# A change to a kernel

A Trainium2 kernel in raw Bass. Each change is traced through the code before it is run; then its result is given, and at the end why.

## The inputs

From the reference program:

~~~python
D_MODEL = 1024
BATCH = 1
SEQ = 256
DEPTH = 1
CHUNK = 64
Q_BLOCK = 128
HEAD_DIM = 64
D_MIX = D_MODEL
SB_HEADS = 8
SB_WIDTH = SB_HEADS * HEAD_DIM
RW_WIDTH = D_MIX - SB_WIDTH
RW_HEADS = RW_WIDTH // HEAD_DIM
DECAY_LORA = 64
AAA_LORA = 64
GATE_LORA = 128
RW_PROJ = 3 * RW_WIDTH + DECAY_LORA + AAA_LORA + GATE_LORA
PROJ_WIDTH = 3 * SB_WIDTH + RW_PROJ
D_FF = 2816
FFN_HALF = 0.5
RMS_EPS = 1e-6
LNX_EPS = 64e-5
GRID_W = 64
CTX_LEN = 256
EPS = 1e-6
N_HEADS = 8
HEAD_DIM_2 = D_MODEL // 16
QK_W = N_HEADS * 2 * HEAD_DIM_2
V_W = N_HEADS * 2 * HEAD_DIM_2
ATTN_SCALE = HEAD_DIM_2 ** -0.5
ROT_FREQS = HEAD_DIM_2 // 4
ROPE_BASE = 10000.0
LAMBDA_STD = 0.1
F_GROUPS = 4
F_GROUP_DIM = D_MODEL // 8
F_W = F_GROUPS * F_GROUP_DIM
Q_OFF = 0
K_OFF = Q_OFF + QK_W
V_OFF = K_OFF + QK_W
F_OFF = V_OFF + V_W
GA_OFF = F_OFF + F_W
GF_OFF = GA_OFF + D_MODEL
PROJ_W = GF_OFF + D_MODEL
N_GROUPS = 4
EXPERTS_PER_GROUP = 4
N_EXPERTS = N_GROUPS * EXPERTS_PER_GROUP
def setup_inputs(seed=0):
    out = dict(first_inputs(seed))
    for name, value in second_inputs(seed + 1).items():
        if name != "x":
            out[name + "_2"] = value
    return out
def setup_inputs(seed=0):
    import zlib
    import numpy as np
    out = dict(_drawn_inputs(seed))
    spreads = {}
    factors = {'sb_q_norm': 3.624,
     'sb_k_norm': 3.914,
     'rw_w2': 5.597,
     'rw_a0': 3.681,
     'rw_k_k': 4.615,
     'rw_k_a': 3.308,
     'rw_ln_w': 3.91,
     'rw_ln_b': 8.0,
     'norm_ffn2': 3.319,
     'b_mod_2': 3.524,
     'norm1_g_2': 8.0,
     'norm2_g_2': 6.545,
     'lam_q1_2': 64.0,
     'lam_k1_2': 64.0,
     'lam_q2_2': 5.192,
     'lam_k2_2': 4.702,
     'subln_g_2': 8.0,
     'b_router_group_2': 8.0,
     'b_router_expert_2': 8.0,
     'final_g_2': 8.106}
    for name, (base, spread) in spreads.items():
        noise = np.random.default_rng([zlib.crc32(name.encode()), seed]).standard_normal(out[name].shape)
        drawn = base * np.exp(spread * noise) if base else spread * noise
        out[name] = __import__('jax').numpy.asarray(drawn.astype(out[name].dtype))
    for name, factor in factors.items():
        out[name] = (out[name] * factor).astype(out[name].dtype)
    return out
~~~

## The kernel

This version passes the check below. Parts that the changes do not touch are left out, as marked.

~~~python
from contextlib import ExitStack
import numpy as np
import concourse.bass as bass
from concourse import mybir
P = 128
F32 = mybir.dt.float32
F32R = mybir.dt.float32r
U32 = mybir.dt.uint32
ACT = mybir.ActivationFunctionType
ALU = mybir.AluOpType
AX_X = mybir.AxisListType.X
T = 256
TT = T // P
D = 1024
KT = D // P
# ... lines 16 to 18 left out
CH = 64
NCH = T // CH
E = 16
# ... lines 22 to 27 left out
SLOT = 2048
RING = 6
HI_RING = 3
# ... lines 31 to 109 left out
def build(nc, a, out):
    ctx = ExitStack()
    with ctx:
# ... lines 113 to 151 left out
        def S(name):
            group = base.get(name, (name, 0))[0]
            if group not in sems:
                sems[group] = ctx.enter_context(nc.semaphore(group))
            return sems[group]
        def W(name, n):
            before = base.get(name, (name, 0))[1]
            return S(name), n + before if before else n
        def sb(name, shape):
            return ctx.enter_context(nc.sbuf_tensor(name, shape, F32))
        def with_r(name, shape):
            whole = sb(name, shape)
            offset = nc.sbuf_base - 4 * int(np.prod(shape[1:]))
            return whole, nc.alloc_sbuf_tensor_at(name + "_r", shape, F32R, offset=offset)
        ring, ring_r = with_r("ring", [P, RING * SLOT])
# ... lines 167 to 169 left out
        hall, hall_r = with_r("hall", [P, 2, KT, T])
        gb = sb("gb", [P, 2, D])
        arena, arena_r = with_r("arena", [P, 27 * 1024])
        modc = sb("modc", [P, 48])
        small = sb("small", [P, 72])
        ps = ctx.enter_context(nc.psum_tensor("ps", [P, 8, 512], F32))
# ... lines 176 to 178 left out
        def V(name, i=0):
            at, _ = VEC_AT[name]
            return vec[:, at + i:at + i + 1]
        def A(blk, n=1024, off=0):
            return arena[:, blk * 1024 + off:blk * 1024 + off + n]
# ... lines 184 to 188 left out
        def slot(n):
            return ring[:, (n % RING) * SLOT:(n % RING + 1) * SLOT]
        def cols(n):
            return slot(n).rearrange("p (k n) -> p k n", k=KT)
        def rows(n):
            return slot(n).rearrange("p (k n) -> p k n", k=2)
        def hi(n):
            blocks = (15, 13, 17) if n < N_WIN2 else (15, 0, 17) if n < N_GATES else (
                (19, 0, 21) if n < N_FO else (11, 21, 6))
            return AR(blocks[n % HI_RING], SLOT)
        def lo(n):
            return ring_r[:, (n % RING) * SLOT:(n % RING + 1) * SLOT]
        def n_split(n):
            return n if n < N_WIN else n - (N_FFN2 - N_WIN)
        def hi_cols(n):
            return hi(n).rearrange("p (k n) -> p k n", k=KT)
        def lo_cols(n):
            return lo(n).rearrange("p (k n) -> p k n", k=KT)
# ... lines 207 to 216 left out
        tag_of_norm = {"f1": "n1", "f2": "n3"}
        norm_after = {"n2": "x1_done", "n3": "x2_done", "n4": "x3_done", "n5": "x4_done"}
        N_FFN1 = 0
        N_WIN = N_FFN1 + 3 * FFC
        N_WOUT = N_WIN + 13
        N_FFN2 = N_WOUT + 4
        N_WIN2 = N_FFN2 + 3 * FFC
# ... lines 224 to 227 left out
        N_EXP = N_O2 + 4
# ... lines 229 to 234 left out
        def ffn_chunks(i):
            use = [n_gate(i), n_up(i)] + ([n_down(i - 1)] if i else [])
            return [n for n in use if n + HI_RING < 3 * FFC]
# ... lines 238 to 240 left out
        wmod, wmod_2 = ([A(j, 2048).rearrange("p (k n) -> p k n", k=KT) for j in js] for js in ((0, 2), (4, 6)))
        mod_acc, mod_acc_2, ctx_acc = A(4, 4096), A(8, 2048), A(10, 2048)
        mod_prod = [A(2, 2048).rearrange("p (k n) -> p k n", k=KT)] * 2
        sg = A(19).rearrange("p (b n) -> p b n", b=2)
# ... lines 245 to 251 stand in the diff
        ubuf = A(4, 1028).rearrange("p (b f n) -> p b f n", b=2, f=2)
        ushift = A(4, 512, 1028).rearrange("p (f n) -> p f n", f=2)
# ... lines 254 to 260 left out
        ab_t, rb_t, ak_t, rk_t = (A(j).rearrange("p (i n) -> p i n", n=CH) for j in (6, 7, 8, 9))
# ... lines 262 to 267 left out
        inv_t, inv_tt, inv_x = (A(j).rearrange("p (i n) -> p i n", n=CH) for j in (23, 11, 15))
        level_a = [A(j).rearrange("p (i n) -> p i n", n=CH) for j in (20, 21)]
# ... lines 270 to 279 left out
        both_hi, both_lo = AR(23, 4096).rearrange("p (c k n) -> p c k n", c=2, k=KT), hall_r
# ... lines 281 to 293 left out
        heads_hi, heads_lo, y_mix_hi, y_mix_lo = (AR(j, 2048).rearrange("p (k n) -> p k n", k=8)
# ... lines 295 to 297 left out
        SLOTS = 64
        w_route, row_f = A(9, 160).rearrange("p (k n) -> p k n", k=KT), A(9, 1044, 160)[0:1, :]
        h_sel = A(0).rearrange("p (k n) -> p k n", k=KT)
# ... lines 301 to 313 left out
        w_gu = [a[k].rearrange("e (k p) n -> e p k n", p=P) for k in ("w_exp_gate_2", "w_exp_up_2")]
        w_dn = a["w_exp_down_2"].rearrange("e (k p) n -> e p k n", p=P)
# ... lines 316 to 320 left out
        def _(sp):
            def load(n, src, it=None, per=0):
                if n >= RING:
                    sp.wait_ge(*W("w_used", at(n - RING + 1, it, per)))
                view = slot(n).rearrange("p (k n) -> p k n", k=src.shape[1])
                sp.dma_start(view, src).then_inc(S(f"w_in_slot{n % RING}"), 16)
# ... lines 327 to 330 left out
            def ffn(n0, tag):
                def chunk(i, it=None):
                    load(n0 + n_gate(i), c256(tag + "_gate", at(i, it, 2)), it, 6)
                    load(n0 + n_up(i), c256(tag + "_up", at(i, it, 2)), it, 6)
                    if i >= 1:
                        load(n0 + n_down(i - 1), r256(tag + "_down", at(i - 1, it, 2)), it, 6)
                for i in range(FFN_PEEL):
                    chunk(i)
                with sp.Fori(0, FFN_LOOP) as it:
# ... lines 340 to 343 left out
                load(n0 + n_down(FFC - 1), r256(tag + "_down", FFC - 1))
            for t in range(TT):
                sp.dma_start(x[:, t, :], a["x"][t * P:(t + 1) * P, :]).then_inc(S(f"x_in{t}"), 16)
            ffn(N_FFN1, "ffn1")
            for j, c in enumerate([6 + c for c in RW_ORDER] + list(range(6))):
                load(N_WIN + j, c256("w_in", c))
            for c in range(4):
                load(N_WOUT + c, r256("w_out", c))
            ffn(N_FFN2, "ffn2")
            W2_ORDER = (4, 5, 6, 7, 0, 1, 2, 3) + tuple(range(8, 22))
            for j, c in enumerate(W2_ORDER):
                load(N_WIN2 + j, c256("w_in_2", c))
            for c in range(2):
                load(N_FO + c, w_four[:, :, c * 512:(c + 1) * 512])
            for c in range(4):
                load(N_AO + c, c256("w_attn_out_2", c))
            for c in range(4):
                load(N_O2 + c, r256("w_out_2", c))
            def expert_pair(e0, it):
                for e in range(2):
                    for w in range(2):
                        for c in range(2):
                            load(N_EXP + 4 * e + 2 * w + c,
                                 w_gu[w][bass.ds(e0 + e, 1), :, :, c * 256:(c + 1) * 256].squeeze(0), it, 12)
                for e in range(2):
                    for c in range(2):
                        load(N_EXP + 8 + 2 * e + c, w_dn[bass.ds(e0 + e, 1), :, 2 * c:2 * c + 2, :].squeeze(0), it, 12)
            sp.wait_ge(*W("rounds", 1))
            n_r = sp.value_load(n_rounds[0:1, 0:1].bitcast(U32), min_val=1, max_val=4)
            with sp.Fori(0, n_r) as r:
                with sp.Fori(0, E // 2) as pair:
                    expert_pair(pair * 2, r * (E // 2) + pair)
            sp.wait_ge(*W("final", 2))
            for t in range(TT):
                sp.dma_start(out[t * P:(t + 1) * P, :], xn[:, t, :]).then_inc(S("stored"), 16)
            sp.wait_ge(*W("stored", 16 * 2))
        @block.gpsimd
        def _(pool):
            def modulate(tag, places, pairs, first, vectors):
                n = len(vectors)
                def load(b, col):
                    pool.dma_start(places[b], w_cols["w_mod_2"][:, :, bass.ds(col, 256)]).then_inc(
                        S(f"wmod_in{b}_{tag}"), 16)
                def chunk(b, it, done, load_next=True):
                    before = 2 * done + b
                    for i, (prod, o) in enumerate(vectors):
                        prod = prod[b]
                        pool.wait_ge(*W("mod_prod_" + tag, it * (2 * n) + (before * n + i + 1)))
                        pool.tensor_tensor(prod[:, 0:4, :], prod[:, 0:4, :], prod[:, 4:8, :], ALU.add).then_inc(
                            S("mod_half_" + tag), 1)
                        pool.wait_ge(*W("mod_half_" + tag, it * (4 * n) + (2 * (before * n + i) + 1)))
                        pool.tensor_tensor(prod[:, 0:2, :], prod[:, 0:2, :], prod[:, 2:4, :], ALU.add).then_inc(
                            S("mod_half_" + tag), 1)
                        pool.wait_ge(*W("mod_half_" + tag, it * (4 * n) + (2 * (before * n + i) + 2)))
                        pool.tensor_tensor(o[:, bass.ds(it * 512 + (done * 512 + b * 256), 256)], prod[:, 0, :],
                                           prod[:, 1, :], ALU.add).then_inc(S("mod_kept_" + tag), 1)
                    pool.wait_ge(*W("mod_kept_" + tag, it * (2 * n) + (before + 1) * n))
                    if load_next:
                        load(b, it * 512 + (first + 512 * (done + 1) + b * 256))
                load(0, first)
                load(1, first + 256)
                with pool.Fori(0, pairs - 1) as it:
# ... lines 406 to 411 left out
            pool.wait_ge(*W("w_used", N_FFN1 + 3 * FFC))
            pool.memset(r_scan, 1.0).then_inc(S("reset_ones"), 1)
            pool.wait_ge(*W("reset_ones", 1))
            pool.memset(r_scan.rearrange("p (c n) -> p c n", n=CH)[:, :, 0:1], 0.0).then_inc(S("reset_mask"), 1)
# ... lines 416 to 419 left out
            for m in (inv_t, inv_tt):
                pool.tensor_copy(m, C("eye_st").unsqueeze(1).broadcast_to([P, 16, CH])).then_inc(S("inv_init"), 1)
            pool.wait_ge(*W("sb_expo", 4))
            for level in range(6):
                for t in range(TT):
                    if level >= 2:
                        pool.wait_ge(*W("inv_x", 2 * (level - 2) + t + 1))
                    s8 = slice(8 * t, 8 * t + 8)
                    pool.tensor_tensor(level_a[level % 2][:, s8, :], ab_t[:, s8, :],
                                       C("levels")[:, level * CH:(level + 1) * CH].unsqueeze(1).broadcast_to(
                                           [P, 8, CH]), ALU.mult).then_inc(S("level_a"), 1)
            pool.wait_ge(*W("inv_x", 12))
            pool.memset(A(20, 2048), 0.0).then_inc(S("u_zero"), 1)
            pool.wait_ge(*W("w_used", N_FFN2))
# ... lines 434 to 439 left out
        def _(pe):
            def weight(n, it=None, per=0):
                pe.wait_ge(*W(f"w_in_slot{n % RING}", at(16 * (n // RING + 1), it, 16 * per // RING)))
            def split_weight(n, it=None, per=0):
                pe.wait_ge(*W("w_lo", at(n_split(n) + 1, it, per)))
            def mm(out_, lhsT, rhs, start=True, stop=True, group=False):
                return pe.matmul(out_, lhsT, rhs, start=start, stop=stop, skip_group_check=group)
            def norm_transposes(tag, b0=0, src=None):
                for t in range(TT):
                    pe.wait_ge(*W(tag + "_scaled", t + 1))
                    for k in range(KT):
                        m = pe.transpose(ps[:, b0 + k // 2, (k % 2) * T + t * P:(k % 2) * T + (t + 1) * P],
                                         (xn if src is None else src)[:, t, k * P:(k + 1) * P], ident)
                        if t == TT - 1 and k % 2:
                            m.then_inc(S(tag + "_turned"), 1)
            def normed(tag):
                pe.wait_ge(*W(tag + "_cols_v", 4))
                pe.wait_ge(*W(tag + "_cols_a", 4))
# ... lines 458 to 462 left out
            def ffn(n0, tag):
                def half(n, bank, it, first=False):
# ... lines 465 to 472 left out
                    m.then_inc(S("w_used"), 1)
                def down(i, it=None):
# ... lines 475 to 485 left out
                    m.then_inc(S("w_used"), 1)
# ... lines 487 to 508 left out
            def out_rows(n0, c):
                weight(n0 + c)
                for f, t in last_first(c == 3, range(2)):
                    lhs = mix[c // 2][:, 2 * (c % 2) + f, :]
                    for h in range(2):
                        m = mm(ps[:, 4 + 2 * t + h, :], lhs[:, t * P:(t + 1) * P],
                               rows(n0 + c)[:, f, h * 512:(h + 1) * 512],
# ... lines 516 to 518 left out
                m.then_inc(S("w_used"), 1)
# ... lines 520 to 524 left out
            norm_transposes("n1", 4)
            ffn(N_FFN1, "f1")
            pe.wait_ge(*W("mod_kept_1", 16))
            pe.wait_ge(*W("consts", 16))
            pe.wait_ge(*W("gate_rows", 32))
            pe.wait_ge(*W("f1_hidden", FFC))
            mod_columns(16, mod_acc[:, D:3 * D]).then_inc(S("mod_sums"), 1)
            for g in range(2):
                for h in range(2):
                    bank = 1 + h if g == 0 else (3 if h == 0 else 0)
                    if bank == 0:
                        pe.wait_ge(*W("mod_cols", 1))
                    first = 3 * g * D + h * 512
                    mm(ps[:, bank, :], ones, mod_acc[:, first:first + 512], stop=False)
# ... lines 539 to 547 stand in the diff
                weight(n)
                if j >= 4:
                    pe.wait_ge(*W("win_copied", j - 3))
                for f in range(2):
                    for k in range(KT):
                        if token_major:
                            m = mm(ps[:, j % 4, f * 256:(f + 1) * 256], h_t[:, k, f * P:(f + 1) * P],
                                   cols(n)[:, k, :], start=k == 0, stop=k == KT - 1)
                        else:
                            m = mm(ps[:, j % 4, f * T:(f + 1) * T], cols(n)[:, k, f * P:(f + 1) * P], h_t[:, k, :],
                                   start=k == 0, stop=k == KT - 1)
                m.then_inc(S("w_used"), 1)
            lora_w, lora_a, lora_g = small_w["w2"], small_w["a2"], small_w["g2"]
            def four(b0, f, sem):
                for k in range(4):
                    m = f(ps[:, b0 + k // 2, (k % 2) * T:(k % 2 + 1) * T], k)
                    if k % 2:
                        m.then_inc(S(sem), 1)
# ... lines 566 to 589 left out
            def by_token(src, b0, sem):
                for t in range(TT):
                    for k in range(4):
                        m = pe.transpose(ps[:, b0 + t, k * P:(k + 1) * P], src[:, k, t * P:(t + 1) * P], ident)
                    m.then_inc(S(sem), 1)
# ... lines 595 to 612 left out
            def gram(src, t, b0, sem):
                for h in range(8):
# ... lines 615 to 618 left out
                    if h % 4 == 3:
                        m.then_inc(S(sem), 1)
# ... lines 621 to 672 left out
            def inv(level, t, what):
                for h in range(8):
                    i = 8 * t + h
                    w, r, bank = {"x": (level_a[level % 2], inv_t, t), "t": (inv_tt, inv_x, 2),
                                  "tt": (inv_x, inv_tt, 3)}[what]
                    for q in range(2):
                        half = slice(q * CH, (q + 1) * CH)
                        m = mm(ps[half, bank, h * CH:(h + 1) * CH], w[half, i, :], r[half, i, :])
                m.then_inc(S("inv_" + what), 1)
            for level in range(6):
                for t in range(TT):
                    pe.wait_ge(*W("level_a", 2 * level + t + 1))
                    if level == 0:
                        pe.wait_ge(*W("inv_init", 2))
                        pe.wait_ge(*W("sb_expo", 4))
# ... lines 688 to 695 stand in the diff
                        if 2 * level + t:
                            pe.wait_ge(*W("t_added", 2 * level + t))
                        inv(level, t, "t")
                    if 2 * level + t:
                        pe.wait_ge(*W("tt_added", 2 * level + t))
                    inv(level, t, "tt")
            for c in range(NCH):
                t, base = c // 2, (c % 2) * CH
                rows_ = slice(base, base + CH)
                pe.wait_ge(*W("tt_added", 12))
                if c:
                    pe.wait_ge(*W("state", c))
                for h in range(8):
                    o = ps[rows_, 0, h * CH:(h + 1) * CH]
# ... lines 710 to 714 left out
                for h in range(8):
                    m = mm(ps[rows_, 1, h * CH:(h + 1) * CH], inv_tt[:, 8 * t + h, :],
# ... lines 717 to 752 left out
            def product(j, group, part=slice(0, 2)):
# ... lines 754 to 775 left out
                if part.stop == 2:
                    m.then_inc(S("w_used"), 1)
# ... lines 778 to 847 left out
            for c in range(2):
# ... lines 849 to 855 left out
                m.then_inc(S("w_used"), 1)
            for c in range(4):
# ... lines 858 to 866 left out
                m.then_inc(S("w_used"), 1)
            for c in range(4):
                n = N_O2 + c
                split_weight(n)
                pe.wait_ge(*W("y_mix_lo", c + 1))
# ... lines 872 to 879 left out
                m.then_inc(S("w_used"), 1)
            norm_transposes("n5", 4)
            normed("n5")
            pe.wait_ge(*W("route_in", 48))
            for t in range(TT):
                for k in range(KT):
# ... lines 886 to 890 left out
            before = C("causal")[:, 0:P]
            sel = rt(4).rearrange("p (t e) -> p t e", t=TT)
            mm(ps[:, 1, 0:16], before, sel[:, 0, :])
            mm(ps[:, 1, 16:32], before, sel[:, 1, :], stop=False)
# ... lines 895 to 902 left out
            def scatter(i, sem=None):
# ... lines 904 to 906 left out
                for t in range(TT):
                    for h in range(2):
                        m = mm(ps[:, 4 + 2 * t + h, :], pick_t[:, t, :], y_e[:, h * 512:(h + 1) * 512], start=False,
                               stop=False, group=True)
                    if sem:
                        m.then_inc(S(sem), 1)
            pe.wait_ge(*W("rounds", 1))
            n_r = pe.value_load(n_rounds[0:1, 0:1].bitcast(U32), min_val=1, max_val=4)
            with pe.Fori(0, n_r * (E // 2)) as i:
                pe.wait_ge(*W("picked", i + 1))
                for k in range(KT):
# ... lines 918 to 923 left out
                pe.wait_ge(*W("h_sel_v", i * 4 + 4))
                pe.wait_ge(*W("h_sel_a", i * 4 + 4))
                for e in range(2):
                    for w in range(2):
                        for c in range(2):
                            n = N_EXP + 4 * e + 2 * w + c
                            weight(n, i, 12)
                            for k in range(KT):
                                m = mm(ps[e * SLOTS:(e + 1) * SLOTS, w, c * 256:(c + 1) * 256],
                                       h_sel[:, k, e * SLOTS:(e + 1) * SLOTS], cols(n)[:, k, :], start=k == 0,
                                       stop=k == KT - 1)
                            m.then_inc(S("w_used"), 1)
                pe.wait_ge(*W("picked_g", i + 1))
                for t in range(TT):
                    m = pe.transpose(ps[:, 3, t * P:(t + 1) * P], pick_g[:, t, :], ident)
                m.then_inc(S("pick_turned"), 1)
# ... lines 940 to 942 left out
                m.then_inc(S("hs_turned"), 1)
                pe.wait_ge(*W("hs_t", i + 1))
                pe.wait_ge(*W("pick_t", i + 2))
                for e in range(2):
                    for c in range(2):
                        n = N_EXP + 8 + 2 * e + c
                        weight(n, i, 12)
                        for f in range(2):
                            for h in range(2):
                                m = mm(ps[e * SLOTS:(e + 1) * SLOTS, 2 + h, :],
                                       hs_t[:, 2 * c + f, e * SLOTS:(e + 1) * SLOTS],
                                       rows(n)[:, f, h * 512:(h + 1) * 512], start=c == 0 and f == 0,
                                       stop=c == 1 and f == 1, group=True)
                        m.then_inc(S("w_used"), 1)
            scatter(n_r * (E // 2), "moe_sum")
            for h in range(2):
                m = mm(ps[:, h, :], ones[0:1, :], row_f[:, h * 512:(h + 1) * 512])
            m.then_inc(S("final_gain"), 1)
        @block.scalar
        def _(act):
            def f(out_, in_, func, **kw):
                return act.activation(out_, in_, func, **kw)
            def norm(tag):
                for t in range(TT):
                    if tag == "n1":
                        act.wait_ge(*W(f"x_in{t}", 16))
                    else:
                        act.wait_ge(*W(norm_after[tag], 2 * (t + 1)))
                    f(xn[:, t, :], x[:, t, :], ACT.Square, accum_out=ssum[:, t:t + 1]).then_inc(S(tag + "_ss"), 1)
                    act.wait_ge(*W(tag + "_ss", t + 1))
                    f(rstd[:, t:t + 1], ssum[:, t:t + 1], ACT.Sqrt, scale=1.0 / D, bias=EPS_COL).then_inc(
                        S(tag + "_root"), 1)
            def norm_cols(tag, gain, shift=None, b0=0, c=1):
                for k in range(4, 8):
                    act.wait_ge(*W(tag + "_turned", k // 2 + 1))
                    f(hall[:, c, k, :], ps[:, b0 + k // 2, (k % 2) * T:(k % 2 + 1) * T], ACT.Identity,
                      scale=gain(k), bias=shift(k) if shift else 0.0).then_inc(S(tag + "_cols_a"), 1)
            def norm_cols_hi(tag, gain):
                for k in range(KT):
                    act.wait_ge(*W(tag + "_turned", k // 2 + 1))
                    f(h_hi[:, k, :], ps[:, 4 + k // 2, (k % 2) * T:(k % 2 + 1) * T], ACT.Copy,
# ... lines 984 to 990 stand in the diff
            act.dma_start(vec[:, :], a["vectors"]).then_inc(S("vec_in"), 16)
# ... lines 992 to 1004 stand in the diff
                    S("gate_rows"), 16)
            def ffn(n0, tag):
                def chunk(i, it=None):
                    act.wait_ge(*W("w_used", at(n0 + n_gate(i) + 1, it, 6)))
# ... lines 1009 to 1011 left out
                    for n in ffn_chunks(i):
                        split(n0 + n + HI_RING, it, 6)
                for i in range(FFN_PEEL):
                    chunk(i)
                with act.Fori(0, FFN_LOOP) as it:
                    chunk(FFN_PEEL, it)
                    chunk(FFN_PEEL + 1, it)
# ... lines 1019 to 1024 stand in the diff
                    act.wait_ge(*W("gates_summed", 2 * g + h + 1))
                    f(gb[:, g, h * 512:(h + 1) * 512], ps[:, bank, :], ACT.Copy).then_inc(S("gates_kept"), 1)
# ... lines 1027 to 1034 stand in the diff
                if j < 7:
                    if j >= 2:
                        act.wait_ge(*W("shifted", j - 1))
                    elif j == 0:
                        act.wait_ge(*W("ubuf_zero", 1))
                    o = ubuf[:, j % 2, :, 1:T + 1]
                elif j < 11:
# ... lines 1042 to 1050 left out
            for k in range(4):
                act.wait_ge(*W("lora_w", k // 2 + 1))
                f(sig_w[:, k, :], ps[:, 4 + k // 2, (k % 2) * T:(k % 2 + 1) * T], ACT.Sigmoid,
                  bias=V("rw_w0", k)).then_inc(S("sig_w"), 1)
            for k in range(4):
                act.wait_ge(*W("lora_a", k // 2 + 1))
                f(av[:, k, :], ps[:, 6 + k // 2, (k % 2) * T:(k % 2 + 1) * T], ACT.Sigmoid,
                  bias=V("rw_a0", k)).then_inc(S("sig_a"), 1)
# ... lines 1059 to 1065 left out
            f(w_end, w_in_.rearrange("p k (c n) -> p k c n", n=CH)[:, :, :, CH - 1], ACT.Copy).then_inc(
# ... lines 1067 to 1125 left out
                act.wait_ge(*W("sb_o", 2 * j + 2))
                f(sq[:, 2 * j:2 * j + 2, :], ps[:, 4 + j, :].rearrange("p (f n) -> p f n", f=2),
                  ACT.Square).then_inc(S("sbo_sq"), 1)
# ... lines 1129 to 1141 stand in the diff
                rows_ = slice((c % 2) * CH, (c % 2 + 1) * CH)
                act.wait_ge(*W("rec_rhs", c + 1))
                act.wait_ge(*W("u_zero", 1))
                f(rhs_z[rows_, c % 2, :], ps[rows_, 0, :], ACT.Copy).then_inc(S("rhs_kept"), 1)
                act.wait_ge(*W("rec_y", c + 1))
                f(y_rw[:, :, c * CH:(c + 1) * CH], ps[:, 2 + c % 2, 0:256].rearrange("p (k n) -> p k n", k=4),
# ... lines 1148 to 1155 left out
            for n in range(HI_RING):
                split(N_FFN2 + n)
            norm("n3")
            norm_cols_hi("n3", lambda k: V("norm_ffn2", k))
# ... lines 1160 to 1165 left out
            ffn(N_FFN2, "f2")
# ... lines 1167 to 1182 left out
            for j in range(22):
                act.wait_ge(*W("w_used", N_WIN2 + j + 1))
# ... lines 1185 to 1194 left out
                else:
                    o = f_t if j < 14 else ga if j < 18 else gf
                    first = 2 * ((j - 12) % 2 if j < 14 else (j - 14) % 4)
                    f(o[:, first:first + 2, :], halves(b0), ACT.Copy).then_inc(S("w2_copied"), 1)
# ... lines 1199 to 1236 left out
            act.dma_start(row_f, a["rows"][:, 0:1044]).then_inc(S("route_in"), 16)
# ... lines 1238 to 1279 left out
            n_r = act.value_load(n_rounds[0:1, 0:1].bitcast(U32), min_val=1, max_val=4)
            with act.Fori(0, n_r * (E // 2)) as i:
# ... lines 1282 to 1285 left out
                for e in range(2):
                    half = slice(e * SLOTS, (e + 1) * SLOTS)
                    act.wait_ge(*W("w_used", i * 12 + (N_EXP + 4 * e + 2)))
# ... lines 1289 to 1291 left out
                act.wait_ge(*W("w_used", i * 12 + (N_EXP + 12)))
# ... lines 1293 to 1300 left out
        def _(v):
# ... lines 1302 to 1307 left out
            def norm_rows(tag):
                for t in range(TT):
                    v.wait_ge(*W(tag + "_root", t + 1))
                    link(v.reciprocal(rstd[:, t:t + 1], rstd[:, t:t + 1]))
                    ts(xn[:, t, :], x[:, t, :], rstd[:, t:t + 1], None, ALU.mult).then_inc(
                        S(tag + "_scaled"), 1)
            def split(n, it=None, per=0):
                v.wait_ge(*W("w_hi", at(n_split(n) + 1, it, per)))
                tt(lo(n), slot(n), hi(n), ALU.subtract).then_inc(S("w_lo"), 1)
# ... lines 1317 to 1321 left out
            def norm_cols(tag, gain, shift=None, b0=0, c=1):
                for k in range(4):
                    v.wait_ge(*W(tag + "_turned", k // 2 + 1))
                    src = ps[:, b0 + k // 2, (k % 2) * T:(k % 2 + 1) * T]
                    o = hall[:, c, k, :]
                    if shift:
                        m = ts(o, src, gain(k), shift(k), ALU.mult, ALU.add)
                    else:
                        m = ts(o, src, gain(k), None, ALU.mult)
                    m.then_inc(S(tag + "_cols_v"), 1)
            def add_rows(tag, used, scale):
                tile_0_of = {"x1_done": 1, "x2_done": 2, "x3_done": 3}
                for t in range(TT):
                    v.wait_ge(*(W("w_used", used) if t else W("tile_0", tile_0_of[tag])))
                    for h in range(2):
                        s = slice(h * 512, (h + 1) * 512)
                        stt(x[:, t, s], ps[:, 4 + 2 * t + h, :], scale, x[:, t, s], ALU.mult, ALU.add).then_inc(
# ... lines 1339 to 1355 left out
            def ffn(n0, tag):
                def chunk(i, it=None):
                    ahead = [n0 + n + HI_RING for n in ffn_chunks(i)]
                    for n in ahead[:1]:
                        split(n, it, 6)
                    v.wait_ge(*W("w_used", at(n0 + n_up(i) + 1, it, 6)))
                    v.wait_ge(*W(tag + "_silu", at(i + 1, it, 2)))
                    if i >= 2:
                        v.wait_ge(*W("w_used", at(n0 + n_down(i - 2) + 1, it, 6)))
# ... lines 1365 to 1372 left out
                    for n in ahead[1:]:
                        split(n, it, 6)
# ... lines 1375 to 1378 left out
                with v.Fori(0, FFN_LOOP) as it:
                    chunk(FFN_PEEL, it)
                    chunk(FFN_PEEL + 1, it)
# ... lines 1382 to 1390 stand in the diff
            def mod_columns(pieces):
                for j, bias, gain in pieces:
                    at_b, g0 = VEC_AT["b_mod_2"][0] + bias, VEC_AT[gain][0]
                    c_ = modc[:, 16 * j + 8:16 * j + 16]
# ... lines 1395 to 1408 stand in the diff
                    v.wait_ge(*W("shifted", j))
                u = ubuf[:, j % 2, :, 1:T + 1]
                link(tt(ushift, ubuf[:, j % 2, :, 0:T], u, ALU.subtract))
                for f in range(2):
# ... lines 1413 to 1416 left out
                    m = stt(o, ushift[:, f, :], V("rw_mu", tile), u[:, f, :], ALU.mult, ALU.add)
# ... lines 1418 to 1422 left out
            v.tensor_tensor_scan(cum.rearrange("p k n -> p (k n)"), r_scan, sig_w.rearrange("p k n -> p (k n)"),
                                 0.0, ALU.mult, ALU.add).then_inc(S("cum"), 1)
# ... lines 1425 to 1428 left out
            for k in range(4):
                ts(kk[:, k, :], xk[:, k, :], V("rw_k_k", k), None, ALU.mult).then_inc(S("kk_raw"), 1)
            v.wait_ge(*W("sig_a", 4))
            for k in range(4):
                m = ts(kf[:, k, :], av[:, k, :], 1.0, V("rw_k_a", k), ALU.subtract, ALU.mult)
            link(m)
            link(stt(kf, kf, 1.0, xk, ALU.add, ALU.mult))
# ... lines 1436 to 1474 left out
            stt(kn, kn, V("sb_k_norm"), sb_sq_k, ALU.mult, ALU.mult).then_inc(S("kn"), 1)
            v.wait_ge(*W("w_end", 1))
            for sem, ab, rb, b0 in (("gram_b", ab_t, rb_t, 0), ("gram_k", ak_t, rk_t, 4)):
                for j in range(4):
                    v.wait_ge(*W(sem, j + 1))
                    src = ps[:, b0 + j, :].rearrange("p (i w n) -> p i w n", w=2, n=CH)
                    for w, o, mask in ((0, ab, "strict"), (1, rb, "incl")):
                        tt(o[:, 4 * j:4 * j + 4, :], src[:, :, w, :],
                           C(mask).unsqueeze(1).broadcast_to([P, 4, CH]), ALU.mult).then_inc(S(sem + "_masked"), 1)
            both = lambda name: C(name).unsqueeze(1).broadcast_to([P, 2, 384])
            def sb_softplus(p):
                g = p % 2
                v.wait_ge(*W("sb_ln", p + 1))
                link(stt(sb_sp[g], ps[:, 2 * g:2 * g + 2, 0:384], 0.0, sb_e[g], ALU.max, ALU.add))
                tt(sb_sp[g], sb_sp[g], both("causal"), ALU.mult).then_inc(S("sb_sp"), 1)
            def sb_exponent(p):
# ... lines 1491 to 1494 left out
                stt(sb_att[g], ps[:, 2 * g:2 * g + 2, 0:384], 0.0, both("causal_add"), ALU.min,
                    ALU.add).then_inc(S("sb_expo"), 1)
# ... lines 1497 to 1502 left out
            v.wait_ge(*W("sbo_root", 1))
            link(v.reciprocal(kn, kn))
# ... lines 1505 to 1519 stand in the diff
                rows_ = slice((c % 2) * CH, (c % 2 + 1) * CH)
                v.wait_ge(*W("rec_u", c + 1))
                v.wait_ge(*W("u_zero", 1))
                v.tensor_copy(u_z[rows_, c % 2, :], ps[rows_, 1, :]).then_inc(S("u_kept"), 1)
                if c < NCH - 1:
                    v.wait_ge(*W("rec_state", c + 1))
                    sums = ps[:, 4, 0:256].rearrange("p (k n) -> p k n", k=4)
                    if c:
                        v.wait_ge(*W("rec_y", c))
                        link(tt(state_sum, sums, state[:, c % 2, :, :], ALU.add))
# ... lines 1530 to 1536 left out
            for k in range(4):
                m = ts(bonus[:, k, :], bonus[:, k, :], V("rw_ln_b", k), None, ALU.add)
# ... lines 1539 to 1542 left out
            for k in range(4):
                m = stt(y_c[:, k, :], y_c[:, k, :], V("rw_ln_w", k), g_rw[:, k, :], ALU.mult, ALU.mult)
# ... lines 1545 to 1548 left out
            tt(mix[1], y_n, bonus, ALU.add).then_inc(S("rw_out"), 1)
# ... lines 1550 to 1568 left out
            ts(small[:, 44:45], V("subln_g_2"), 1.0 - LAM_INIT, None, ALU.mult).then_inc(S("head_gain"), 1)
# ... lines 1570 to 1582 left out
            for j in range(8):
# ... lines 1584 to 1591 left out
                if j < 4:
                    tt(k_all[:, 2 * j:2 * j + 2, T:2 * T], rope_raw[g], rope_sh[g], ALU.add).then_inc(
# ... lines 1594 to 1612 left out
            def combine(n):
# ... lines 1614 to 1623 left out
                stt(o, probs[n % 4][:, 1, :], s_[:, 1:2], o, ALU.mult, ALU.add).then_inc(S("att_a"), 1)
# ... lines 1625 to 1661 left out
            for c in range(2):
                v.wait_ge(*W("w_used", N_FO + c + 1))
# ... lines 1664 to 1667 left out
            for c in range(4):
# ... lines 1669 to 1671 left out
                v.wait_ge(*W("w_used", N_AO + c + 1))
                link(tt(ga[:, s2, :], ga[:, s2, :], ps[:, 4 + c, :].rearrange("p (f n) -> p f n", f=2), ALU.mult))
                tt(y_mix[:, s2, :], y_mix[:, s2, :], ga[:, s2, :], ALU.add).then_inc(S("y_mix"), 1)
                split(N_O2 + c)
                v.wait_ge(*W("y_mix_hi", c + 1))
                tt(y_mix_lo[:, s2, :], y_mix[:, s2, :], y_mix_hi[:, s2, :], ALU.subtract).then_inc(
                    S("y_mix_lo"), 1)
            def add_gated(tag, gate, b0, used=None):
                for t in range(TT):
                    v.wait_ge(*(W("moe_sum", t + 1) if used is None else W("w_used", used) if t else
                                W("tile_0", 4)))
                    for h in range(2):
                        s = slice(h * 512, (h + 1) * 512)
                        link(tt(gated[:, t, s], ps[:, b0 + 2 * t + h, :], gb[:, gate, s], ALU.mult))
                        tt(x[:, t, s], x[:, t, s], gated[:, t, s], ALU.add).then_inc(S(tag), 1)
# ... lines 1687 to 1720 left out
            tt(rt(4), rt(13), rt(16), ALU.add).then_inc(S("chosen"), 1)
# ... lines 1722 to 1736 left out
            for r in range(4):
                tab = lambda m: m[:, 32 * r:32 * r + 32].rearrange("p (e t) -> p e t", t=TT)
                ts(tab(pos_tab), turned(rt(20)), -float(SLOTS * r), None, ALU.add).then_inc(S("tables"), 1)
# ... lines 1740 to 1763 left out
            n_r = v.value_load(n_rounds[0:1, 0:1].bitcast(U32), min_val=1, max_val=4)
            with v.Fori(0, n_r * (E // 2)) as i:
                v.wait_ge(*W("gathered", i * 2 + 2))
                for k in range(4):
                    ts(h_sel[:, k, :], ps[:, 0, k * P:(k + 1) * P], mod(3, k), mod(2, k), ALU.mult,
                       ALU.add).then_inc(S("h_sel_v"), 1)
                for e in range(2):
                    half = slice(e * SLOTS, (e + 1) * SLOTS)
                    v.wait_ge(*W("w_used", i * 12 + (N_EXP + 4 * e + 4)))
# ... lines 1773 to 1777 left out
                v.wait_ge(*W("w_used", i * 12 + (N_EXP + 12)))
# ... lines 1779 to 1800 left out
~~~

## The check

Each version is built for the chip and then run in the instruction-level simulator with its race detector on. The run must end, and the outputs must be finite and agree with the reference within bounds. A version can fail by a data race, a semaphore race, a deadlock, NaN or inf, wrong values, a read of memory that it has not written, or a refusal by the build. The simulator fills memory that was never written with NaN and refuses most reads of bytes that still belong to an earlier tile.

## Change 1, to the kernel above

~~~diff
--- before.py
+++ after.py
@@ -245,7 +245,7 @@
         hid, hid_lo, hid_hi = (m.rearrange("p (b f n) -> p b f n", b=2, f=2) for m in (A(20), AR(20), AR(12)))
         h_lo, h_hi = hall_r[:, 0], hall_r[:, 1]
         xn = A(25, 2048).rearrange("p (t n) -> p t n", t=TT)
-        gate_rows = A(25, 2048)
+        gate_rows = A(23, 2048)
         rw_x = {0: tiles(0), 4: tiles(1), 8: tiles(2)}
         xr, xk, xv = rw_x[0], rw_x[4], rw_x[8]
         x_wa, x_g, t_w, s_g = (A(3, 256, 256 * j) for j in range(4))
@@ -539,9 +539,9 @@
                     m = mm(ps[:, bank, :], ones[0:1, :], gate_rows[0:1, g * D + h * 512:g * D + h * 512 + 512],
                            start=False)
                     m.then_inc(S("gates_summed"), 1)
+            norm_transposes("n2", 4)
+            normed("n2")
             pe.wait_ge(*W("gates_kept", 4))
-            norm_transposes("n2")
-            normed("n2")
             h_t = hall[:, 1]
             def project(j, token_major=False):
                 n = N_WIN + j
@@ -688,8 +688,8 @@
                     else:
                         pe.wait_ge(*W("t_added", 2 * level + t - 1))
                     inv(level, t, "x")
-                for t in range(TT):
-                    pe.wait_ge(*W("x_kept", 2 * level + t + 1))
+                for t in range(TT if level else 0):
+                    pe.wait_ge(*W("x_kept", 2 * level + t - 1))
                     if level:
                         pe.wait_ge(*W("tt_added", 2 * level + t - 1))
                     if level < 5:
@@ -984,7 +984,7 @@
                       scale=gain(k)).then_inc(S(tag + "_hi"), 1)
             def split(n, it=None, per=0):
                 act.wait_ge(*W(f"w_in_slot{n % RING}", at(16 * (n // RING + 1), it, 16 * per // RING)))
-                if n >= HI_RING:
+                if n_split(n) >= HI_RING and not N_FFN2 <= n < N_FFN2 + HI_RING:
                     act.wait_ge(*W("w_used", at(n - HI_RING + 1, it, per)))
                 f(hi(n), slot(n), ACT.Copy).then_inc(S("w_hi"), 1)
             early = CONSTS["ident"][1] + CONSTS["eps"][1]
@@ -992,13 +992,14 @@
             act.dma_start(cst[:, 0:early], a["consts"][:, 0:early]).then_inc(S("ident_in"), 16)
             act.wait_ge(*W("ident_in", 16))
             norm("n1")
-            for n in range(HI_RING):
-                split(N_FFN1 + n)
+            split(N_FFN1)
             act.dma_start(cst[:, early:], a["consts"][:, early:]).then_inc(S("consts"), 16)
             act.wait_ge(*W("vec_in", 16))
+            norm_cols_hi("n1", lambda k: V("norm_ffn1", k))
+            split(N_FFN1 + 1)
+            split(N_FFN1 + 2)
             c0 = VEC_AT["c_2"][0]
             f(vec[:, c0:c0 + 16], vec[:, c0:c0 + 16], ACT.Silu).then_inc(S("c_silu"), 1)
-            norm_cols_hi("n1", lambda k: V("norm_ffn1", k))
             for g in range(2):
                 first = ROW_AT["b_mod_2"][0] + (2 + 3 * g) * D
                 act.dma_start(gate_rows[0:1, g * D:(g + 1) * D], a["rows"][:, first:first + D]).then_inc(
@@ -1019,6 +1020,7 @@
                 for i in range(FFN_PEEL + 2 * FFN_LOOP, FFC):
                     chunk(i)
             ffn(N_FFN1, "f1")
+            norm("n2")
             for g in range(2):
                 for h in range(2):
                     bank = 1 + h if g == 0 else (3 if h == 0 else 0)
@@ -1027,8 +1029,7 @@
             act.dma_start(small_w["w2"][0:64, :], a["rw_w2"]).then_inc(S("small_w"), 16)
             act.dma_start(small_w["a2"][64:128, :], a["rw_a2"]).then_inc(S("small_w"), 16)
             act.dma_start(small_w["g2"], a["rw_g2"]).then_inc(S("small_w"), 16)
-            norm("n2")
-            norm_cols("n2", lambda k: V("norm_mix", k))
+            norm_cols("n2", lambda k: V("norm_mix", k), None, 4)
             def copy_out(j):
                 act.wait_ge(*W("w_used", N_WIN + j + 1))
                 bank = ps[:, j % 4, :].rearrange("p (f n) -> p f n", f=2)
@@ -1129,13 +1130,13 @@
             act.wait_ge(*W("sbo_ms", 2))
             f(kn, banks(6), ACT.Sqrt, bias=EPS_COL).then_inc(S("sbo_root"), 1)
             act.wait_ge(*W("sb_out", 4))
-            for level in range(6):
+            for level in range(1, 6):
                 for t in range(TT):
                     i = 2 * level + t
                     act.wait_ge(*W("inv_x", i + 1))
-                    if level:
-                        act.wait_ge(*W("inv_tt", i - 1))
-                        act.wait_ge(*W("inv_t", i - 1))
+                    if level > 1:
+                        act.wait_ge(*W("inv_tt", i - 3))
+                        act.wait_ge(*W("inv_t", i - 3))
                     f(inv_x[:, 8 * t:8 * t + 8, :], ps[:, t, :].rearrange("p (i n) -> p i n", n=CH),
                       ACT.Copy).then_inc(S("x_kept"), 1)
             for c in range(NCH):
@@ -1382,9 +1383,10 @@
                 for i in range(FFN_PEEL + 2 * FFN_LOOP, FFC):
                     chunk(i)
             norm_rows("n1")
-            for n in range(HI_RING):
-                split(N_FFN1 + n)
+            split(N_FFN1)
             norm_cols_lo("n1", lambda k: V("norm_ffn1", k))
+            split(N_FFN1 + 1)
+            split(N_FFN1 + 2)
             v.wait_ge(*W("c_silu", 1))
             ffn(N_FFN1, "f1")
             add_rows("x1_done", N_FFN1 + 3 * FFC, 0.5)
@@ -1395,14 +1397,14 @@
                     link(tt(modc[:, 16 * j:16 * j + 16], ps[:, 0, 16 * j:16 * j + 16], vec[:, at_b:at_b + 16],
                             ALU.add))
                     stt(c_, c_, 1.0, vec[:, g0:g0 + 8], ALU.add, ALU.mult).then_inc(S("mod_cols"), 1)
+            norm_rows("n2")
             v.wait_ge(*W("mod_sums", 1))
             mod_columns([(1, 24, "norm2_g_2")])
             v.wait_ge(*W("consts", 16))
             for q in range(2):
                 ts(small[:, 20 + q:21 + q], V("sb_q_norm"), C("half")[:, q:q + 1], 0.125, ALU.mult,
                    ALU.mult).then_inc(S("q_gain"), 1)
-            norm_rows("n2")
-            norm_cols("n2", lambda k: V("norm_mix", k))
+            norm_cols("n2", lambda k: V("norm_mix", k), None, 4)
             def shift(j):
                 v.wait_ge(*W("win_copied", j + 1))
                 if j:
@@ -1505,15 +1507,21 @@
             for k in range(4):
                 stt(mix[0][:, k, :], banks(4)[:, k, :], V("sb_out_norm", k), kn[:, k, :], ALU.mult,
                     ALU.mult).then_inc(S("sb_out"), 1)
-            for level in range(6):
+            for t in range(TT):
+                s8 = slice(8 * t, 8 * t + 8)
+                v.wait_ge(*W("inv_x", t + 1))
+                tt(inv_t[:, s8, :], inv_t[:, s8, :], ps[:, t, :].rearrange("p (i n) -> p i n", n=CH),
+                   ALU.add).then_inc(S("t_added"), 1)
+                tt(inv_tt[:, s8, :], inv_tt[:, s8, :], level_a[0][:, s8, :], ALU.add).then_inc(S("tt_added"), 1)
+            for level in range(1, 6):
                 for t in range(TT):
                     i = 2 * level + t
                     s8 = slice(8 * t, 8 * t + 8)
                     if level < 5:
-                        v.wait_ge(*W("inv_t", i + 1))
+                        v.wait_ge(*W("inv_t", i - 1))
                         tt(inv_t[:, s8, :], inv_t[:, s8, :], ps[:, 2, :].rearrange("p (i n) -> p i n", n=CH),
                            ALU.add).then_inc(S("t_added"), 1)
-                    v.wait_ge(*W("inv_tt", i + 1))
+                    v.wait_ge(*W("inv_tt", i - 1))
                     tt(inv_tt[:, s8, :], inv_tt[:, s8, :], ps[:, 3, :].rearrange("p (i n) -> p i n", n=CH),
                        ALU.add).then_inc(S("tt_added"), 1)
             for c in range(NCH):
~~~

### Trace

1. The diff, hunk by hunk.
- `gate_rows` moves from arena blocks 25-26 to 23-24.
- PE: `norm_transposes("n2", 4)` now targets banks 4-7 and runs before the `gates_kept` wait.
- PE inversion: at level 0 only `inv(0, t, "x")` remains; the `x_kept` index falls by 2.
- ACT `split`: a new condition on the `w_used` wait.
- ACT start: one split, then `norm_cols_hi("n1")`, then two splits, then `c_silu`.
- ACT: `norm("n2")` goes ahead of the gate copies, and `norm_cols("n2")` reads from bank 4.
- ACT inversion: levels 1 to 5, with counts on `inv_tt` and `inv_t` lowered by 2.
- DVE start: the same split order.
- DVE: `norm_rows("n2")` goes ahead of `mod_sums`, and `norm_cols` takes b0=4.
- DVE inversion: a level-0 loop adds banks 0 and 1 into `inv_t` and `level_a[0]` into `inv_tt`; later counts fall by 2.

2. `gate_rows` at 23-24. The DMA goes out early on ACT, and PE reads `gate_rows[0:1, g * D + h * 512:...]` after `gate_rows` reaches 32. `inv_t` is also `A(23)`, and the pool writes it with `pool.tensor_copy(m, C("eye_st")...)`. Can that write pass the PE read of the g=0 row? The printed wait before it is `w_used` at `N_FFN1 + 3 * FFC`, which does not cover the gate matmuls. Lines 416 to 419 stand between and are left out, so this remains open and carries no verdict. The move does take `gate_rows` off `xn` (25-26), which the earlier `norm("n2")` overwrites.

3. Order around n2. ACT: ffn, `norm("n2")`, which needs `x1_done` 2 and 4, then the `gates_summed` waits. DVE: `add_rows("x1_done")`, `norm_rows("n2")`, which needs `n2_root`, then `mod_sums`, then `mod_cols`. PE: `mod_sums`, three gate banks, `mod_cols` 1 for bank 0, the fourth gate bank, then the transposes, which need `n2_scaled`. Is there a cycle? `n2_root` depends only on `x1_done`, which depends only on PE's FFN; `mod_cols` depends on `n2_root` and `mod_sums`; gate copies depend on PE. `normed("n2")` needs ACT columns, which follow four gate copies, all of whose matmuls are already issued. No cycle.

4. Banks of n2. Transposes for t=0 write banks 4-7. Could DVE still be reading banks 6 and 7 for t=1 in `add_rows`? The `n2_scaled` increment comes from an op behind those four `stt` in the DVE queue; the Trainium skill gives that queue as strict FIFO, with an op starting only after the pipeline empties unless it is not held. The t=1 `stt` come before a linked reciprocal and the scaling op, so their PSUM reads are finished. `norm_cols` reads banks 4-5 on DVE and 6-7 on ACT, each after its `n2_turned` count. `project` writes banks 0-3 after `gates_kept` 4. These close.

5. FFN1 start. ACT issues `split(N_FFN1)` and then hi columns; DVE does `norm_rows`, `split(N_FFN1)`, lo columns, then two splits. `w_hi` counts 1, 2, 3 are still raised in n order. `c_silu` is waited for on DVE after all of this, and ACT raises it after its own splits, which wait only on DMA. No hang.

6. `split` condition. For FFN1 with n≥3 it behaves as before. For `N_FFN2` to `N_FFN2+2` the wait on `w_used` disappears. These write `hi` blocks 15, 13 and 17 after ACT's recurrence work. Block 15 is `inv_x`, whose last PE read precedes `tt_added` 12, hence `rec_rhs`, on which ACT has waited. Other tenants of 13-18 lie in left-out lines, so nothing more follows here.

7. Algebra of level 0. With both inverses at identity, "x" gives `level_a[0].T` in bank t; "t" would give the same and "tt" its transpose, `level_a[0]`. Thus `inv_t += bank t` and `inv_tt += level_a[0]` are the right values.

8. Counts of the inversion.
- Level 0: PE raises `inv_x` to 1 and 2; DVE raises `t_added` and `tt_added` to 2 each.
- Level 1, t=0: PE waits `t_added` 1 for "x", so bank 0 has been read. ACT waits `inv_x` 3 and raises `x_kept` to 1; PE waits `x_kept` 2+0-1=1, `tt_added` 1, `t_added` 2, raises `inv_t` to 1, waits `tt_added` 2, raises `inv_tt` to 1. DVE waits `inv_t` i-1=1 and `inv_tt` 1.
- Level 2, t=0 (i=4): ACT waits `inv_tt` 1 and `inv_t` 1, the level-1 reads of `inv_x`.
- Level 5, t=1 (i=11): `x_kept` 10, `inv_tt` 10, `tt_added` reaches 12; `inv_x` totals 12. PE's final `tt_added` 12 and the pool's `inv_x` 12 are reachable. No deadlock.

9. New reader of `level_a[0]`. DVE runs `v.wait_ge(*W("inv_x", t + 1))`, adds the bank, then `tt(inv_tt[:, s8, :], inv_tt[:, s8, :], level_a[0][:, s8, :], ALU.add)`. The data is written first: PE waited on `level_a` t+1 before raising `inv_x`, so read-after-write holds. Who overwrites it next? The pool, at level 2, writes `level_a[level % 2]`, which is again `level_a[0]`, block 20, the same `s8`.

10. What holds that pool write? `if level >= 2: pool.wait_ge(*W("inv_x", 2 * (level - 2) + t + 1))`. For level 2, t=0 the count is 1; for t=1 it is 2. These are the very counts that release the DVE read. They show that PE's level-0 matmul has finished with the block, and say nothing about DVE.

11. Is another order available? The pool's own earlier work is levels 0 and 1, gated by `sb_expo` 4. PE's level-1 "x" waits on `t_added`, but the pool's level 2 needs only `inv_x` 1 and 2, raised at level 0. No `tt_added` wait appears in the pool's loop. On the DVE side the read comes after the attention tail, `sbo_root` and the four `sb_out` ops, and after the `inv_t` add. The pool may therefore write level 2 into block 20 before or while DVE reads level 0. The Trainium skill describes the engines as independent processors ordered only by semaphores. The suspicion stands: a write-after-read on SBUF with nothing between, for both t. If the pool wins, `inv_tt` also takes the level-2 mask instead of level 0.

12. Remaining place. `pool.memset(A(20, 2048), 0.0)` after `inv_x` 12 is behind the DVE read, since PE's level-1 "tt" waits on `tt_added` before the later `inv_x` counts. Closed.

13. Weighing. Waits and counts are consistent and the arithmetic is right, so a hang is not expected. The unordered pair on `level_a[0]` between the pool's level-2 product and DVE's level-0 add exists on every schedule and is settled by printed lines. Steps 2 and 6 leave only unseen matters. The forecast is that the race detector stops the run there, ahead of any comparison of values.

Verdict before the run: it fails with a data race (chance of passing: 4 in 100).

### Result

The version failed with a data race.

~~~text
RaceCondition: Single-core race (core 0)
READ(arena) without proper synchronization with prior op WRITE(arena) which is Pool instruction #85, but this READ is only synchronized with Pool instructions through #81.
Prior Instruction I-537 :  PL TensorTensor wait:S[inv_x]>=1 out=[dt.float32@arena_set+20480:[[27648, 128], [1, 512]]] in=[dt.float32@arena_set+6144:[[27648, 128], [1, 512]], dt.float32@cst_set+1538:[[3862, 128], [0, 8], [1, 64]]] op=AluOpType.mult  update:S[level_a]++1
Current Instruction I-7598 : DVE TensorTensor out=[dt.float32@arena_set+11264:[[27648, 128], [1, 512]]] in=[dt.float32@arena_set+11264:[[27648, 128], [1, 512]], dt.float32@arena_set+20480:[[27648, 128], [1, 512]]] op=AluOpType.add  update:S[tt_added]++1
~~~

## Trying a fix

Steps 9 to 11 found this. Pool #85, waiting on `inv_x` 1, is the level-2, t=0 write to arena+20480 (block 20); DVE I-7598 reads it into `inv_tt` (block 11), ordered only through #81. The Pool must wait for `tt_added` `t + 1` at level 2, covering both halves.

~~~diff
--- before.py
+++ after.py
@@ -425,4 +425,6 @@
                     if level >= 2:
                         pool.wait_ge(*W("inv_x", 2 * (level - 2) + t + 1))
+                    if level == 2:
+                        pool.wait_ge(*W("tt_added", t + 1))
                     s8 = slice(8 * t, 8 * t + 8)
                     pool.tensor_tensor(level_a[level % 2][:, s8, :], ab_t[:, s8, :],
~~~

DVE raises `tt_added` 1 and 2 on the adds that read the two halves of `level_a[0]`, so each level-2 write follows its reader. Those adds need only level-0 work, so no cycle arises; level 4 is covered by PE's level-2 counts. The remaining risk is later: `split` for `N_FFN2` no longer waits on `w_used`, and tenants of blocks 13, 14, 17 and 18 are partly in left-out lines. Chance of passing: 79 in 100.

The patched version passed the check.

The run confirms the forecast; the patched version was not run on a chip. The patch cures the fault. Each half of Pool's level-2 product now starts after the Vector engine's level-0 adds on that half; a start before the add that reads `level_a[0]` was the fault. "must wait for `tt_added`" is too strong: `inv_t` 1 and 2 follow PE's waits on it. "need only level-0 work" omits the `sb_out` operations queued before; that no cycle arises all the same is borne out by the run, which ended. The `split` hunk was not tested alone.

## Why change 1 failed

A count orders a write only behind the work that it covers; a new reader has to be ordered before the write as well, for example by a count of its own or through a chain of waits. In the printed lines of the kernel before change 1 only PE read `level_a`, and `inv_x` was PE's own count. The rule comes from the code and the message. A chip is harmed too: the Trainium skill's architecture overview has engines run in parallel, ordered only by semaphores, so `inv_tt` could take level-2 values.

The trace in hindsight. The forecast was right. Steps 9 to 11 decided it.

The memset of step 12 is ordered behind the DVE read through such a chain. Within a level both "x" calls are issued before "tt", so `inv_x` reaches 4 before the level-1 waits on `tt_added`; the later counts, 5 to 12, come after those waits, and the memset waits for 12.

Step 2's doubt about `gate_rows` and `inv_t`, and step 6's about other tenants of blocks 13 to 18, rested on left-out lines. The patched version keeps both hunks and passed, so neither stopped the check; the printed lines alone do not show what orders them.

To carry over. When a change lets a second engine read a buffer directly, find the next writer of that buffer and check that its wait follows the new reader's completion, directly or through a chain of waits, and not only the old reader's.
